# A change to a kernel

A Trainium2 kernel in raw Bass. Each change is traced through the code before it is run; then its result is given, and at the end why.

## The inputs

From the reference program:

~~~python
D_MODEL = 1024
BATCH = 1
SEQ = 1024
DEPTH = 2
N_MIXERS = 2
HEAD_DIM = 64
ROPE_THETA = 500000.0
ROT_DIM = HEAD_DIM // 4
DIL_GROUPS = ((128, 1), (512, 4), (2048, 16))
DIL_HEADS = 4
N_DIL_HEADS = len(DIL_GROUPS) * DIL_HEADS
DIL_WIDTH = N_DIL_HEADS * HEAD_DIM
WIN_BLOCK = 64
MEM_LEN = 256
MEM_HEADS = 4
MEM_WIDTH = MEM_HEADS * HEAD_DIM
MLA_HEADS = 8
MLA_NOPE = 64
MLA_ROPE = 32
MLA_V = 64
Q_LORA = 256
KV_LORA = 128
MLA_Q_BLOCK = 128
N_GROUPS = 4
EXPERTS_PER_GROUP = 8
N_EXPERTS = N_GROUPS * EXPERTS_PER_GROUP
TOP_K = 2
D_EXPERT = 512
MOE_BLOCK = 128
LN_EPS = 1e-5
RMS_EPS = 1e-6
NEG_INF = -1e30
ALPHA = (2 * DEPTH) ** 0.25
BETA = (8 * DEPTH) ** -0.25
N_A_LAYERS = (DEPTH + 1) // 2
N_B_LAYERS = DEPTH // 2
A_IN_WIDTH = 3 * DIL_WIDTH + MEM_WIDTH
B_IN_WIDTH = Q_LORA + KV_LORA + MLA_ROPE + MEM_WIDTH
A_OUT_IN = DIL_HEADS * HEAD_DIM + MEM_WIDTH
B_OUT_IN = MLA_HEADS * MLA_V + MEM_WIDTH
kernel_name = "hybrid_dilated_mla_hmoe_encoder"
def setup_inputs(seed: int = 0) -> dict:
    key = jax.random.key(seed)
    ks = iter(jax.random.split(key, 32))
    def nrm(shape, scale):
        return jax.random.normal(next(ks), shape, jnp.float32) * scale
    D = D_MODEL
    return {
        "x": nrm((BATCH, SEQ, D), 1.0),
        "mem": nrm((BATCH, MEM_LEN, D), 1.0),
        "a_w_in": nrm((N_A_LAYERS, D, A_IN_WIDTH), D ** -0.5),
        "a_w_out": nrm((N_A_LAYERS, A_OUT_IN, D), A_OUT_IN ** -0.5 * BETA),
        "b_w_in": nrm((N_B_LAYERS, D, B_IN_WIDTH), D ** -0.5),
        "b_q_norm": 1.0 + nrm((N_B_LAYERS, Q_LORA), 0.02),
        "b_w_qb": nrm((N_B_LAYERS, Q_LORA, MLA_HEADS * (MLA_NOPE + MLA_ROPE)), Q_LORA ** -0.5),
        "b_kv_norm": 1.0 + nrm((N_B_LAYERS, KV_LORA), 0.02),
        "b_w_kvb": nrm((N_B_LAYERS, KV_LORA, MLA_HEADS * (MLA_NOPE + MLA_V)), KV_LORA ** -0.5),
        "b_w_out": nrm((N_B_LAYERS, B_OUT_IN, D), B_OUT_IN ** -0.5 * BETA),
        "mem_w_kv": nrm((DEPTH, D, 2 * MEM_WIDTH), D ** -0.5),
        "ln_mix_g": 1.0 + nrm((DEPTH, D), 0.02),
        "ln_mix_b": nrm((DEPTH, D), 0.02),
        "ln_ffn_g": 1.0 + nrm((DEPTH, D), 0.02),
        "ln_ffn_b": nrm((DEPTH, D), 0.02),
        "router_w_grp": nrm((DEPTH, D, N_GROUPS), D ** -0.5),
        "router_b_grp": nrm((DEPTH, N_GROUPS), 0.01),
        "router_w_exp": nrm((DEPTH, D, N_EXPERTS), D ** -0.5),
        "router_b_exp": nrm((DEPTH, N_EXPERTS), 0.01),
        "exp_w_gate": nrm((DEPTH, N_EXPERTS, D, D_EXPERT), D ** -0.5),
        "exp_w_up": nrm((DEPTH, N_EXPERTS, D, D_EXPERT), D ** -0.5),
        "exp_w_down": nrm((DEPTH, N_EXPERTS, D_EXPERT, D), D_EXPERT ** -0.5 * BETA),
    }
def setup_inputs(seed=0):
    import zlib
    import numpy as np
    out = dict(_drawn_inputs(seed))
    spreads = {}
    factors = {'b_q_norm': 8.0, 'b_kv_norm': 8.0, 'router_b_grp': 7.754, 'router_b_exp': 7.27}
    for name, (base, spread) in spreads.items():
        noise = np.random.default_rng([zlib.crc32(name.encode()), seed]).standard_normal(out[name].shape)
        drawn = base * np.exp(spread * noise) if base else spread * noise
        out[name] = __import__('jax').numpy.asarray(drawn.astype(out[name].dtype))
    for name, factor in factors.items():
        out[name] = (out[name] * factor).astype(out[name].dtype)
    return out
~~~

## The kernel

This version passes the check below. Parts that the changes do not touch are left out, as marked.

~~~python
import numpy as np
from contextlib import ExitStack
import concourse.bass as bass
from concourse import mybir
F32 = mybir.dt.float32
I32 = mybir.dt.int32
ALU = mybir.AluOpType
ACT = mybir.ActivationFunctionType
AX = mybir.AxisListType
P = 128
D = 1024
S = 1024
DEPTH = 2
KT = D // P
TT = S // P
HALF = 512
DH = 64
DIL_GROUPS = ((128, 1), (512, 4), (2048, 16))
NG = len(DIL_GROUPS)
GH = 4
GW = GH * DH
PADW = S + 2 * DH
MEM = 256
# ... lines 24 to 38 left out
WIDE, NARROW = 64, 32
CAP = WIDE + NARROW
# ... lines 41 to 45 left out
VW = GH * DV
OSTR = VW + GH
PART = 4096
def build(nc, io):
    with ExitStack() as ctx:
        def sb(name, shape, dt=F32):
            return ctx.enter_context(nc.sbuf_tensor(name, shape, dt))
        def sem(name):
            return ctx.enter_context(nc.semaphore(name))
# ... lines 55 to 57 left out
        km_t = sb("mem_keys_t", [P, 2, MEM])
        v_mem = sb("mem_values", [P, 2, VW])
        ln_gb = sb("ln_gb", [P, 2, D])
# ... lines 61 to 69 left out
        mean_var = sb("ln_mean_var", [P, TT, 2])
        std = sb("ln_std", [P, TT])
        rstd = sb("ln_rstd", [P, TT, 2])
# ... lines 73 to 87 left out
        ps = ctx.enter_context(nc.psum_tensor("banks", [P, 8, HALF], F32))
# ... lines 89 to 97 left out
        def by_head(v):
            return v.rearrange("p a (h c) -> p a h c", c=DV)
        def ring_at(kb, *shape):
            return at(kb, *shape, base=ring)
        X = at(0, TT, D)
# ... lines 103 to 116 left out
        mem_w = [at(0, KT, 2 * GW), ring_at(48, KT, 2 * GW)]
        mem_t = [at(16, KT, MEM), ring_at(64, KT, MEM)]
# ... lines 119 to 136 left out
        xs = at(32, 2, D)
        xs_t = [at(40, KT, CAP), at(44, KT, CAP)]
# ... lines 139 to 141 left out
        ys = at(56, 2, D)
# ... lines 143 to 147 left out
        slot_d = [nc.dram_tensor(f"overflow_rows_{l}", [SLOTS + CAP, 2], I32).ap() for l in range(DEPTH)]
        y_d = [nc.dram_tensor(f"expert_out_{l}", [2 * S, D], F32).ap() for l in range(DEPTH)]
        consts_in = sem("consts_in")
        infos_in = sem("infos_in")
        zeroed = sem("zeroed")
# ... lines 153 to 158 stand in the diff
        mem_kv_dve = sem("mem_kv_dve")
        x_in = [sem("x_in0"), sem("x_in1")]
        x_rest_in = [sem("x_rest_in0"), sem("x_rest_in1")]
        w_in = [sem("w_in0"), sem("w_in1")]
# ... lines 163 to 204 left out
        rs_step = sem("rstd_step")
        rs_done = sem("rstd_done")
        norm_done = sem("norm_done")
# ... lines 208 to 213 stand in the diff
        xt_dve = sem("xt_dve")
        r_ps = sem("router_ps")
        r_out = sem("router_out")
# ... lines 217 to 239 left out
        y_act = sem("y_act")
        y_dve = sem("y_dve")
        ys_out = [sem("ys_out0"), sem("ys_out1")]
# ... lines 243 to 258 left out
        lat_scaled = sem("lat_scaled")
        lat_ps = sem("lat_ps")
        lat_t = sem("lat_t")
        head_act = sem("head_act")
# ... lines 263 to 269 stand in the diff
            eng.sem_inc(fenced, 1)
        LAYER_UNITS = [NG * TT + TT, MLA_H * TT + TT]
        unit0 = {(0, g): g * TT for g in range(NG)}
# ... lines 273 to 288 left out
        def pipeline(eng, step, begun=False, before_last=None):
# ... lines 290 to 294 left out
            with eng.Fori(1, (TT - 2) // 2) as i:
# ... lines 296 to 299 left out
                before_last()
            step((0, TT), False, False, True)
        def straight(step, begun=False):
# ... lines 303 to 310 stand in the diff
        def plus(v, k):
            return (v[0], v[1] + k)
        def idx(v):
            return 2 * v[0] + v[1]
        def early(v, n):
            return isinstance(v[0], int) and idx(v) < n
# ... lines 317 to 320 left out
        def kv_of(layer, g):
            return (km_t, v_mem, qm_t) if g == "mem" else (k_t, v_a, q_t)
# ... lines 323 to 376 left out
        before = at(52, TT + 1, NE)
        hot_ids = at(48, 2, TT, 2, NE)
        hot_slot = at(56, 2, TT, CAP)
        @block.sync
# ... lines 381 to 388 stand in the diff
                if g == 1:
                    sp.wait_ge(mem_proj, 1)
                if g == 2:
                    sp.wait_ge(dve_full, 8)
                    sp.wait_ge(act_full, 13)
                w = io["a_w_in"][0].rearrange("(k p) n -> p k n", p=P)
                def weights(j):
                    return sp.dma_start(w_a[b][:, j], w[:, :, j * NG * GW + g * GW:j * NG * GW + (g + 1) * GW])
                src = io["x_t"][g].rearrange("(k p) n -> p k n", p=P)
                first = DH + HALF
                weights(0).then_inc(w_in[b], 16)
# ... lines 400 to 403 left out
                if g == 0:
                    sp.wait_ge(mem_proj, 1)
                    sp.dma_start(w_qm_a, w[:, :, 3 * NG * GW:]).then_inc(wqm_in, 16)
            def rope_loads(g):
                if g > 0:
                    sp.wait_ge(probs_t, g * TT)
                sp.dma_start(rope_a, io["rope_a"][g].rearrange("c p n -> p c n")).then_inc(rope_in, 16)
            def mask_load(m, b, units=0):
                if units > 0:
                    sp.wait_ge(masked, units)
                sp.dma_start(masked_by[:, b], io["masks"][m]).then_inc(mask_in[b], 16)
# ... lines 415 to 433 left out
            sp.dma_start(ident[:], io["ident"]).then_inc(consts_in, 16)
            sp.dma_start(tri[:], io["tri"]).then_inc(consts_in, 16)
            sp.dma_start(infos[:], io["infos"]).then_inc(infos_in, 16)
            mask_load(0, 0)
            mask_load(1, 1)
            for l in range(DEPTH):
                sp.dma_start(slot_d[l], io["nowhere"]).then_inc(slots_cleared, 16)
# ... lines 441 to 461 left out
            sp.dma_start(X, io["x"].rearrange("(t p) d -> p t d", p=P)).then_inc(x_res_in, 16)
            sp.dma_start(w_out[0], io["a_w_out"][0].rearrange("(k p) n -> p k n", p=P)).then_inc(wout_in, 16)
            def gb_loads(i, names, l):
                if i > 0:
                    sp.wait_ge(x_ready, i * (TT - 1))
                    sp.wait_ge(x_last, i)
                for c, n in enumerate(names):
                    sp.dma_start(ln_gb[:, c], io[n][l:l + 1].to_broadcast([P, D])).then_inc(gb_in, 16)
            def router_loads(l):
# ... lines 471 to 473 left out
                sp.dma_start(w_router[:, :, 0:N_GRP], io["router_w_grp"][l].rearrange("(k p) n -> p k n", p=P)).then_inc(router_in, 16)
# ... lines 475 to 485 left out
            def expert_phase(l):
# ... lines 487 to 518 left out
                if l == 1:
                    sp.wait_ge(ov[0]["xs"], 16)
                sp.dma_start(over_idx[0:CAP], slot_d[l][0:CAP]).then_inc(o["idx"], 16)
# ... lines 522 to 529 left out
                with sp.If(n_over > 0):
                    with sp.Fori(0, n_over) as j:
                        e = sp.value_load(over_i[0:1, bass.ds(j, 1)], min_val=0, max_val=NE - 1)
                        sp.wait_ge(gu_ps, NE * (l + 1) - (l == 1))
                        for m in range(2):
                            sp.dma_start(part_rows(OVER_SLOTS[l][m]), part_src(l, m, e)).then_inc(o["w_in"], 16)
                        sp.wait_ge(down_ps, NE * (l + 1) - (l == 1))
                        sp.dma_start(part_rows(OVER_SLOTS[l][2]), part_src(l, 2, e)).then_inc(o["w_in"], 16)
                        sp.wait_ge(o["out"], 16 * j + 16)
                        sp.dma_start(over_idx[0:CAP], slot_d[l][bass.ds(j * CAP + CAP, CAP)]).then_inc(o["idx"], 16)
# ... lines 540 to 542 left out
                for b in range(2):
                    sp.wait_ge(ys_out[b], 256 * (l + 1))
# ... lines 545 to 556 left out
            sp.dma_start(w_v, io["b_w_kvb"][0].rearrange("p (h c) -> p h c", c=2 * DH)[:, :, DH:]).then_inc(b_in, 16)
            sp.dma_start(rope_b[DH:QKB], io["rope_b"].rearrange("c p n -> p c n")).then_inc(b_in, 16)
            sp.dma_start(rms_g[:], io["b_norms"]).then_inc(b_in, 16)
            def head_weights(h, hb, first):
# ... lines 561 to 563 left out
                sp.dma_start(w_q_head[:, hb], io["b_w_qb"][0].rearrange("(k p) n -> p k n", p=P)[:, :, bass.ds(h * QKB, QKB)]).then_inc(hw_in[hb], 16)
                sp.dma_start(w_k_head[:, hb], io["b_w_kvb"][0][:, bass.ds(h * 2 * DH, DH)]).then_inc(hw_in[hb], 16)
# ... lines 566 to 570 left out
            sp.dma_start(w_out[1], io["b_w_out"][0].rearrange("(k p) n -> p k n", p=P)).then_inc(wout_in, 16)
# ... lines 572 to 576 left out
            for t in range(TT):
                wait_tokens(sp, 3, t)
                sp.dma_start(io["out"][t * P:(t + 1) * P], X[:, t]).then_inc(out_stored, 16)
            sp.wait_ge(out_stored, 16 * TT)
        @block.gpsimd
        def _(pool):
# ... lines 583 to 586 left out
            for v in (v_a, v_mem[:]):
                last = nc.gpsimd.memset(by_head(v)[:, :, :, DH:], 1.0)
# ... lines 589 to 599 left out
            def norm_scale(i, store_to=None):
                pool.wait_ge(gb_in, 32 * (i + 1))
                for t in range(TT):
                    n = i * (TT - 1) + t + 1
# ... lines 604 to 611 stand in the diff
            def experts(l):
                pool.wait_ge(r_ps, TT * (l + 1))
                nc.gpsimd.memset(xs[:], 0.0).then_inc(zeroed, 1)
# ... lines 615 to 621 left out
                def gather(e, n, b, first=False):
# ... lines 623 to 625 left out
                    nc.gpsimd.tensor_copy(g_idx[0:CAP, b:b + 1], idx_all[0:CAP, 0, bass.ds(e, 1)]).then_inc(idx_set, 1)
                    pool.wait_ge(idx_set, gathers_copy(e))
                    fence(pool)
                    pool.indirect_dma_start(xs[0:CAP, b], None, x1_d[l][:, :],
                                            bass.IndirectOffsetOnAxis(ap=g_idx[0:CAP, b:b + 1], axis=0),
                                            bounds_check=S - 1, oob_is_err=False).then_inc(xs_in[b], 16)
                def scatter(e, n, b, first=False):
                    if not first:
                        pool.wait_ge(ys_out[b], 16 * n)
                    nc.gpsimd.tensor_copy(s_idx[0:CAP, b:b + 1], idx_all[0:CAP, 1, bass.ds(e, 1)]).then_inc(idx_set, 1)
                    pool.wait_ge(idx_set, scatters_copy(e))
                    pool.wait_ge(y_act, 2 * n + b + 1)
                    pool.wait_ge(y_dve, 2 * n + b + 1)
                    fence(pool)
                    pool.indirect_dma_start(y_d[l][:, :], bass.IndirectOffsetOnAxis(ap=s_idx[0:CAP, b:b + 1], axis=0),
                                            ys[0:CAP, b], None, bounds_check=2 * S - 1, oob_is_err=False).then_inc(ys_out[b], 16)
# ... lines 642 to 657 left out
                for t in range(TT):
                    for k in range(2):
                        pool.indirect_dma_start(slot_d[l][:, :], bass.IndirectOffsetOnAxis(ap=slots_i[:, t, k:k + 1], axis=0),
                                                infos[:, t, k, :], None, bounds_check=SLOTS - 1, oob_is_err=False).then_inc(o["slots"], 16)
                scatter(NE - 4, n0 + NE // 2 - 2, 0)
                def over_gather(n):
                    pool.wait_ge(o["idx"], 16 * n + 16)
                    fence(pool)
                    pool.indirect_dma_start(xs[0:CAP, 0], None, x1_d[l][:, :],
                                            bass.IndirectOffsetOnAxis(ap=over_idx[0:CAP, 0:1], axis=0),
                                            bounds_check=S - 1, oob_is_err=False).then_inc(o["xs"], 16)
# ... lines 669 to 671 left out
                    scatter(e, n0 + e // 2, e % 2)
                pool.wait_ge(o["xs"], 16)
                n_over = pool.value_load(over_i[0:1, NOVER:NOVER + 1], min_val=0, max_val=NOVER)
# ... lines 675 to 680 stand in the diff
                        over_gather(j + 1)
                        pool.wait_ge(o["xs"], 16 * j + 32)
                        fence(pool)
# ... lines 684 to 693 left out
            norm_scale(3)
        @block.tensor
        def _(pe):
# ... lines 697 to 710 stand in the diff
                n = na[0]
                if n >= 2:
                    pe.wait_ge(act_free, n - 1)
                for k, (l_, r_) in enumerate(products):
                    last = mm(ps[:, 4 + n % 2, 0:cols], l_, r_, k == 0, k == len(products) - 1)
                last.then_inc(act_full, 1)
                na[0] += 1
            def for_dve(products):
# ... lines 719 to 721 left out
                for k, (l_, r_) in enumerate(products):
                    last = mm(ps[:, n % 4, :], l_, r_, k == 0, k == KT - 1)
                last.then_inc(dve_full, 1)
                nd[0] += 1
            def group_projection(g):
                b = g % 2
                uses = g // 2 + 1
                pe.wait_ge(w_in[b], 16 * uses)
# ... lines 730 to 732 left out
                for n, (j, h) in enumerate(QK_ORDER):
                    if n == 2:
                        pe.wait_ge(x_rest_in[b], 32 * uses)
                    c0 = DH + h * HALF
                    for_dve([(w_a[b][:, j // 2, k, (j % 2) * P:(j % 2 + 1) * P], x_t[b][:, k, c0:c0 + HALF]) for k in range(KT)])
                pe.wait_ge(wv_in[b], 16 * uses)
                for t in range(9 if g == 0 else 8):
                    if g > 0 and t == 7:
                        attention_step(0, g)((0, -1), True, False, False)
                    c0 = t * P + (0 if g == 0 else DH)
                    for_act(GW, [(x_t[b][:, k, c0:c0 + P], w_a[b][:, 2, k]) for k in range(KT)])
                if g == 0:
                    pe.wait_ge(wqm_in, 16)
                    for j in range(2):
                        for h in range(2):
                            if j == 1 and h == 1:
                                attention_step(0, g)((0, -1), True, False, False)
                            c0 = DH + h * HALF
                            for_act(HALF, [(w_qm_a[:, k, j * P:(j + 1) * P], x_t[b][:, k, c0:c0 + HALF]) for k in range(KT)])
            def attention_step(layer, g):
                keys, vals, queries = kv_of(layer, g)
                u0 = unit0[(layer, g)]
                def step(v, ahead, now, behind):
                    if ahead:
# ... lines 757 to 764 left out
                        if u0 > 0 or not early(w, 2):
                            pe.wait_ge(probs, u0 + idx(w) - 1)
# ... lines 767 to 799 left out
            def group_attention(layer, g):
# ... lines 801 to 804 left out
                else:
                    pe.wait_ge(mem_kv_act, layer + 1)
                    pe.wait_ge(mem_kv_dve, layer + 1)
# ... lines 808 to 907 left out
            def experts(l):
# ... lines 909 to 927 left out
                def down_of(e, n, b):
                    pe.wait_ge(ht_out, n0 + e + 1)
                    if not (isinstance(e, int) and n0 + e == 0):
                        pe.wait_ge(y_act, n0 + e)
# ... lines 932 to 953 left out
                pe.wait_ge(y_act, n0 + NE)
# ... lines 955 to 957 left out
                with pe.If(n_over > 0):
                    with pe.Fori(0, n_over) as j:
                        pe.wait_ge(o["xs"], 16 * j + 16)
                        row_transposes(0).then_inc(o["pe_steps"], 1)
                        pe.wait_ge(o["w_in"], 48 * j + 48)
                        pe.wait_ge(o["dve_steps"], 4 * j + 1)
                        gate_up([part_view(OVER_SLOTS[l][m]) for m in range(2)], xs_t[0]).then_inc(o["pe_steps"], 1)
                        pe.wait_ge(o["dve_steps"], 4 * j + 2)
                        hidden_transposes().then_inc(o["pe_steps"], 1)
# ... lines 967 to 972 stand in the diff
                pe.nop()
            def expert_sums():
                pe.wait_ge(diag_done, 1)
                for t in range(TT):
# ... lines 977 to 979 left out
                    for h in range(2):
                        for k in range(2):
                            last = mm(ps[:, 2 * (t % 4) + h], gate_diag[:, t, k], y_all[:, t, k, h * HALF:(h + 1) * HALF], k == 0, k == 1)
                    last.then_inc(sum_ps, 1)
            def token_latents(t):
# ... lines 985 to 988 left out
                for_act(LAT, [(XT[:, k, t * P:(t + 1) * P], w_in_b[:, k, 0:LAT]) for k in range(KT)])
# ... lines 990 to 1005 left out
            def head_projection(h, j):
# ... lines 1007 to 1017 left out
                elif j == 2:
                    for half in range(2):
                        mm(ps[half * DH:(half + 1) * DH, 7, :], w_k_head[:, hb],
                           ckv_t[:, half * HALF:(half + 1) * HALF]).then_inc(head_ps, 1)
# ... lines 1022 to 1090 left out
            pe.wait_ge(mem_kv_act, 2)
            pe.wait_ge(mem_kv_dve, 2)
# ... lines 1093 to 1105 left out
        def _(act):
            na = [0]
            def copy_out(dst):
                n = na[0]
                act.wait_ge(act_full, n + 1)
                src = ps[:, 4 + n % 2, 0:dst.shape[-1]]
                nc.scalar.copy(dst, src).then_inc(act_free, 1)
# ... lines 1113 to 1119 stand in the diff
                for t in range(9 if g == 0 else 8):
                    n = na[0]
                    act.wait_ge(act_full, n + 1)
                    nc.scalar.copy(by_head(v_a)[:, t, :, 0:DH], ps[:, 4 + n % 2, 0:GW].rearrange("p (h c) -> p h c", h=GH)).then_inc(act_free, 1)
                    na[0] += 1
                if g == 0:
                    for j in range(2):
                        for h in range(2):
                            copy_out(qm_t[:, j, h * HALF:(h + 1) * HALF])
            def group_attention(layer, g):
# ... lines 1130 to 1132 left out
                def step(v, ahead, now, behind):
                    if now:
                        u = u0 + idx(v)
# ... lines 1136 to 1139 left out
                        if nch == 2:
                            nc.scalar.copy(prob_t[:, b, 0:HALF], ps[:, 4]).then_inc(pt_act, 1)
# ... lines 1142 to 1153 left out
                    if behind and g != "mem":
                        x = plus(v, -1)
                        b = x[1] % 2
                        act.wait_ge(pv, u0 + idx(x) + 1)
                        if not (g == 0 and early(x, 2)):
                            act.wait_ge(o_stored[b], STORED0[g] + STORED_PER[g] * after(x, b))
                        nc.scalar.copy(o_stage[:, b, 0:VW], ps[:, 6 + b, 0:VW]).then_inc(o_out, 1)
# ... lines 1161 to 1164 left out
            def std_and_norm(i, t):
                n = i * TT + t + 1
                act.wait_ge(mv_done, n)
                nc.scalar.activation(std[:, t:t + 1], mean_var[:, t, 1:2], ACT.Sqrt, bias=eps[:, 0:1]).then_inc(sd_done, 1)
                act.wait_ge(rs_done, n)
                nc.scalar.activation(X[:, t], X[:, t], ACT.Identity, bias=rstd[:, t, 1:2], scale=rstd[:, t, 0:1]).then_inc(norm_done, 1)
            def token_copies(i, t):
                n = i * TT + t + 1
                act.wait_ge(xt_ps, n)
                nc.scalar.copy(XT[:, 0:4, t * P:(t + 1) * P], ps[:, 6].rearrange("p (a b) -> p a b", a=4)).then_inc(xt_act, 1)
            def out_projection(l):
                def mix_copy(t):
# ... lines 1177 to 1180 left out
                    nc.scalar.copy(mix_t[:, t % 2, 0:n].rearrange("p a b -> p (a b)"), ps[:, 4, 0:n * P]).then_inc(mixt_act, 1)
# ... lines 1182 to 1189 left out
            def routing(l):
# ... lines 1191 to 1196 left out
                nc.scalar.activation(X, X, ACT.Copy, scale=ALPHA).then_inc(x_scaled, 1)
            def silu():
                both = ps[:, 2:4].rearrange("p a b -> p (a b)")[:, 0:6 * P].rearrange("p (c u n) -> p c u n", c=3, u=2)
                return nc.scalar.activation(sil, both[:, :, 0], ACT.Silu)
            def experts(l):
                n0 = NE * l
                r0 = RING_USES * l
                def silu_of(e):
                    act.wait_ge(gu_ps, n0 + e + 1)
                    silu().then_inc(silu_done, 1)
                def rows_out(e, b, n):
                    act.wait_ge(down_ps, n0 + e + 1)
                    if not (isinstance(n, int) and n == 0):
                        act.wait_ge(ys_out[b], 16 * n)
                    for g in range(2):
                        nc.scalar.copy(ys[WIDE:CAP, b, g * 256:(g + 1) * 256], ps[NARROW * g:NARROW * g + NARROW, 7, 0:256])
                    nc.scalar.copy(ys[0:WIDE, b, 0:HALF], ps[0:WIDE, 6]).then_inc(y_act, 1)
# ... lines 1214 to 1216 left out
                        silu_of(2 * i + 1 + b)
                        rows_out(2 * i + b, b, r0 + i)
                silu_of(NE - 1)
                for b in range(2):
                    rows_out(NE - 2 + b, b, r0 + NE // 2 - 1)
                o = ov[l]
                act.wait_ge(over_done, l + 1)
                n_over = act.value_load(over_i[0:1, NOVER:NOVER + 1], min_val=0, max_val=NOVER)
                with act.If(n_over > 0):
# ... lines 1226 to 1231 stand in the diff
            def raw_latents(t):
                n = na[0]
                act.wait_ge(act_full, n + 1)
# ... lines 1235 to 1237 left out
                for c, (lo, hi) in enumerate(((0, QL), (QL, QL + KVL))):
                    nc.scalar.activation(square[:, t % 2, lo:hi], ps[:, bank, lo:hi], ACT.Square, accum_out=rms_ss[:, t, c:c + 1])
                nc.scalar.copy(latent[:, t], ps[:, bank, 0:LAT]).then_inc(act_free, 1)
                na[0] += 1
            def latent_norms():
                act.wait_ge(act_free, PC["B"][0] + TT)
                for c, width in enumerate((QL, KVL)):
                    last = nc.scalar.activation(rms_ss[:, :, c], rms_ss[:, :, c], ACT.Sqrt, bias=eps[:, 1:2], scale=1.0 / width)
                last.then_inc(rms_std, 1)
                for j in range(2):
                    for h in range(2):
                        copy_out(qm_t[:, j, h * HALF:(h + 1) * HALF])
                act.wait_ge(b_in, 48)
                for t in range(TT):
# ... lines 1252 to 1256 left out
                    nc.scalar.copy(k_rot[DH:QKB, t * P:(t + 1) * P], ps[DH:QKB, bank + 1, 0:P]).then_inc(lat_t, 1)
                for t in range(TT):
                    copy_out(v_b[:, t])
            def head_copy(h, j):
# ... lines 1261 to 1264 left out
                half = j - 2 if j > 2 else 0
                nc.scalar.copy(dst, ps[half * DH:(half + 1) * DH, 7]).then_inc(head_act, 1)
            def latent_attention():
# ... lines 1268 to 1279 left out
                def turned(u, hd):
# ... lines 1281 to 1283 left out
                    nc.scalar.copy(prob_t[:, hd, 0:HALF], ps[:, 4]).then_inc(pt_act, 1)
# ... lines 1285 to 1324 left out
        def _(dve):
# ... lines 1326 to 1330 left out
                return link
            merge_link = chain(mstep, [0])
            route_link = chain(rstep, [0])
# ... lines 1334 to 1340 stand in the diff
                dve.wait_ge(rope_in, 16 * (g + 1))
                if g > 0:
                    dve.wait_ge(scores, g * TT)
                    dve.wait_ge(pv, g * TT)
                for m, (j, h) in enumerate(QK_ORDER):
# ... lines 1346 to 1348 left out
                    cols = slice(h * HALF, (h + 1) * HALF)
                    dve.wait_ge(dve_full, n + 1)
                    nc.vector.stream_shuffle(rope_tmp[:, 2 * b], bank, swap_a).then_inc(rope_a_s, 1)
                    nc.vector.tensor_tensor(rope_tmp[:, 2 * b + 1], bank, rope_a[:, 0, cols], ALU.mult).then_inc(rope_b_s, 1)
                    dve.wait_ge(rope_a_s, n + 1)
                    nc.vector.tensor_tensor(rope_tmp[:, 2 * b], rope_tmp[:, 2 * b], rope_a[:, 1, cols], ALU.mult).then_inc(rope_c_s, 1)
                    dve.wait_ge(rope_b_s, n + 1)
                    dve.wait_ge(rope_c_s, n + 1)
                    dst = q_t[:, j, cols] if j < 2 else k_t[:, j - 2, DH + h * HALF:DH + (h + 1) * HALF]
                    nc.vector.tensor_tensor(dst, rope_tmp[:, 2 * b], rope_tmp[:, 2 * b + 1], ALU.add).then_inc(dve_free, 1)
            def group_attention(layer, g):
# ... lines 1360 to 1362 left out
                def step(v, ahead, now, behind):
                    if ahead:
# ... lines 1365 to 1385 left out
                        dve.wait_ge(masked, staged0[(layer, g)] + idx(x) + 1)
                        nc.vector.tensor_scalar(neg_max[:, b], stat[:, b, 0], -SCALE_A, None, ALU.mult).then_inc(max_ready, 1)
                    if now:
# ... lines 1389 to 1393 left out
                        if nch == 2:
                            nc.vector.tensor_copy(prob_t[:, b, HALF:], ps[:, 5]).then_inc(pt_dve, 1)
# ... lines 1396 to 1398 left out
                    if behind and g == "mem":
                        x = plus(v, -1)
                        b = x[1] % 2
                        dve.wait_ge(pv, u0 + idx(x) + 1)
                        sums = ps[:, 6 + b, 0:VW].rearrange("p (h c) -> p h c", h=GH)
                        nc.vector.reciprocal(recip_den[:, b].rearrange("p (h a) -> p h a", a=1), sums[:, :, DH:]).then_inc(den_ready, 1)
                        dve.wait_ge(den_ready, DEN0[layer] + idx(x) + 1)
                        off = GW if layer == 0 else 0
                        nc.vector.tensor_tensor(
                            mix[layer][:, bass.ds(idx(x), 1), off:off + GW].rearrange("p a (h c) -> p (a h) c", h=GH),
                            sums[:, :, 0:DH],
                            recip_den[:, b].rearrange("p (h a) -> p h a", a=1).to_broadcast([P, GH, DH]), ALU.mult).then_inc(o_out, 1)
# ... lines 1411 to 1434 left out
            def merge():
                for t in range(TT):
                    for g in range(NG):
                        o = part(t, g)
                        wt = merge_e[:, t, g].rearrange("p (h a) -> p h a", a=1).to_broadcast([P, GH, DH])
                        last = nc.vector.tensor_tensor(o, o, wt, ALU.mult)
                    merge_link(last)
                    m2 = mix[0][:, t, 0:GW].rearrange("p (h c) -> p h c", h=GH)
                    merge_link(nc.vector.tensor_tensor(m2, part(t, 0), part(t, 1), ALU.add))
                    nc.vector.tensor_tensor(m2, m2, part(t, 2), ALU.add).then_inc(mix_done, 1)
            def tile_stats(i, t):
                n = i * TT + t
                dve.wait_ge(z_done, n + 1)
                for h in range(2):
                    last = nc.vector.bn_stats(stats[:, t % 2, h], X[:, t, h * HALF:(h + 1) * HALF])
                last.then_inc(st_done, 1)
                dve.wait_ge(st_done, n + 1)
                nc.vector.bn_aggr(mean_var[:, t], stats[:, t % 2]).then_inc(mv_done, 1)
# ... lines 1453 to 1460 stand in the diff
                dve.wait_ge(norm_done, (i + 1) * TT)
                nc.vector.tensor_tensor(X[:, t], X[:, t], ln_gb[:, 0], ALU.mult).then_inc(last_gmul, 1)
                dve.wait_ge(last_gmul, i + 1)
                nc.vector.tensor_tensor(X[:, t], X[:, t], ln_gb[:, 1], ALU.add).then_inc(x_last, 1)
# ... lines 1465 to 1468 left out
            def out_projection(l):
# ... lines 1470 to 1473 left out
                for t in range(TT + 3):
                    if t >= 3:
                        token_copies(i, t - 3)
                    if t < TT:
                        dve.wait_ge(y_ps, l * TT + t + 1)
                        nc.vector.scalar_tensor_tensor(out=X[:, t], in0=X[:, t], scalar=ALPHA,
                                                       in1=ps[:, 2 * (t % 2):2 * (t % 2) + 2].rearrange("p a b -> p (a b)"),
                                                       op0=ALU.mult, op1=ALU.add).then_inc(z_done, 1)
                    if t >= 3:
                        dve.wait_ge(r_ps, l * TT + t - 2)
                        nc.vector.tensor_tensor(logits[:, t - 3], ps[:, 5, 256:256 + NR], b_router[:], ALU.add).then_inc(r_out, 1)
# ... lines 1485 to 1490 left out
            def routing(l):
# ... lines 1492 to 1532 left out
                for k in range(2):
                    V.tensor_tensor(hot_slot[:, k], bc(rank[:, k], CAP),
                                    T_SLOT.rearrange("p (a n) -> p a n", a=1).to_broadcast([P, TT, CAP]), ALU.is_equal).then_inc(index_hot, 1)
# ... lines 1536 to 1544 left out
                V.tensor_scalar(idx_all[0:CAP].rearrange("p c e -> p (c e)"), ps[0:CAP, 2, 0:2 * NE], float(NOWHERE), None, ALU.add).then_inc(route_done, 1)
            def overflow_plan(l):
# ... lines 1547 to 1570 left out
                V.tensor_scalar(slots_i[:].rearrange("p t k -> p k t"), over_slot, float(-CAP), None, ALU.add).then_inc(over_done, 1)
            def experts(l):
# ... lines 1573 to 1584 left out
                def wide_out(b, g):
                    return V.tensor_copy(ys[0:WIDE, b, g * HALF:(g + 1) * HALF], ps[WIDE * g:WIDE * g + WIDE, 6])
# ... lines 1587 to 1596 left out
                def rows_out(e, b, n):
                    dve.wait_ge(down_ps, n0 + e + 1)
                    if not (isinstance(n, int) and n == 0):
                        dve.wait_ge(ys_out[b], 16 * n)
                    for g in range(2, 4):
                        narrow_out(b, g)
                    wide_out(b, 1).then_inc(y_dve, 1)
# ... lines 1604 to 1627 left out
                for b in range(2):
                    dve.wait_ge(ys_out[b], 16 * 16 * (l + 1))
                dve.wait_ge(over_done, l + 1)
                n_over = dve.value_load(over_i[0:1, NOVER:NOVER + 1], min_val=0, max_val=NOVER)
                with dve.If(n_over > 0):
                    with dve.Fori(0, n_over) as j:
                        dve.wait_ge(o["pe_steps"], 4 * j + 1)
                        rows_copy(0).then_inc(o["dve_steps"], 1)
                        dve.wait_ge(o["pe_steps"], 4 * j + 2)
                        dve.wait_ge(o["silu"], j + 1)
                        gated().then_inc(o["dve_steps"], 1)
# ... lines 1639 to 1647 stand in the diff
                dve.nop()
            def expert_sum(t, b):
                nc.vector.scalar_tensor_tensor(out=X[:, t], in0=y_in[:, b, 0], scalar=gates[:, t, 0:1], in1=X[:, t],
                                               op0=ALU.mult, op1=ALU.add).then_inc(fz, 1)
                dve.wait_ge(fz, t + 1)
                nc.vector.scalar_tensor_tensor(out=X[:, t], in0=y_in[:, b, 1], scalar=gates[:, t, 1:2], in1=X[:, t],
                                               op0=ALU.mult, op1=ALU.add).then_inc(z_done, 1)
            def combine(l):
                i = 2 * l + 1
                dve.wait_ge(x_scaled, l + 1)
                for t in range(TT + 3):
                    if t < TT:
                        b = t % 2
                        if l == 1:
                            dve.wait_ge(sum_ps, t + 1)
                            nc.vector.tensor_tensor(X[:, t], X[:, t], ps[:, 2 * (t % 4):2 * (t % 4) + 2].rearrange("p a b -> p (a b)"),
                                                    ALU.add).then_inc(z_done, 1)
# ... lines 1665 to 1668 left out
                        if l == 0 and t == 0:
                            mem_values(1)
                    if 1 <= t < TT + 1:
# ... lines 1672 to 1677 stand in the diff
                V = nc.vector
                dve.wait_ge(rms_std, 1)
                V.reciprocal(rms_ss[:], rms_ss[:]).then_inc(rms_r, 1)
                dve.wait_ge(rms_r, 1)
                for t in range(TT):
                    V.tensor_scalar(latent[:, t, 0:QL], latent[:, t, 0:QL], rms_ss[:, t, 0:1], None, ALU.mult)
                    V.tensor_scalar(latent[:, t, QL:QL + KVL], latent[:, t, QL:QL + KVL], rms_ss[:, t, 1:2], None, ALU.mult).then_inc(lat_scaled, 1)
                dve.wait_ge(lat_t, TT)
                dve.wait_ge(b_in, 48)
                rows = slice(DH, QKB)
                step = chain(k_rot_step, [0])
                for h in range(2):
                    cols = slice(h * HALF, (h + 1) * HALF)
                    step(V.stream_shuffle(rope_tmp_b[rows, 0], k_rot[rows, cols], swap_b))
                    step(V.tensor_tensor(rope_tmp_b[rows, 0], rope_tmp_b[rows, 0], rope_b[rows, 1, cols], ALU.mult))
                    step(V.tensor_tensor(rope_tmp_b[rows, 1], k_rot[rows, cols], rope_b[rows, 0, cols], ALU.mult))
# ... lines 1694 to 1697 left out
            def head_rope(h, j):
# ... lines 1699 to 1705 left out
                V.tensor_tensor(rope_tmp_b[rows, 1], ps[rows, 7], rope_b[rows, 0, cols], ALU.mult).then_inc(hr_b, 1)
                dve.wait_ge(hr_a, n)
                V.tensor_tensor(rope_tmp_b[rows, 0], rope_tmp_b[rows, 0], rope_b[rows, 1, cols], ALU.mult).then_inc(hr_c, 1)
                dve.wait_ge(hr_b, n)
                dve.wait_ge(hr_c, n)
                V.tensor_tensor(q_heads[h % 4][rows, cols], rope_tmp_b[rows, 0], rope_tmp_b[rows, 1], ALU.add).then_inc(head_dve, 1)
            def latent_attention():
# ... lines 1713 to 1717 left out
                def maximum(u, hd):
                    n = 2 * u + hd
                    dve.wait_ge(scores, u0 + n + 1)
                    V.tensor_reduce(stat[:, hd, 0, 0:1], ps[:, 2 * hd:2 * hd + 2].rearrange("p a b -> p (a b)"), AX.X, ALU.max).then_inc(row_max, 1)
                    dve.wait_ge(row_max, n + 1)
                    V.tensor_scalar(neg_max[:, hd, 0:1], stat[:, hd, 0, 0:1], -SCALE_B, None, ALU.mult).then_inc(max_ready, 1)
                def turned(u, hd):
                    dve.wait_ge(probs_t, u0 + 2 * u + hd + 1)
                    dve.wait_ge(pv, u0 + 2 * u)
                    V.tensor_copy(prob_t[:, hd, HALF:], ps[:, 5]).then_inc(pt_dve, 1)
# ... lines 1728 to 1730 left out
                for u in range(PAIR_UNITS):
# ... lines 1732 to 1745 left out
                    V.tensor_tensor(mla_t[:, m, t * P:(t + 1) * P], ps[:, 6, 0:P], recip_t[:], ALU.mult).then_inc(o_out, 2)
# ... lines 1747 to 1821 left out
def kernel(**inputs):
# ... lines 1823 to 1837 left out
    io, arrays = {}, {}
    for n, v in a.items():
        arrays[f"in_{n}"] = v
        io[n] = nc.dram_tensor(f"in_{n}", v.shape, mybir.dt.from_np(v.dtype), kind="ExternalInput").ap()
    io["out"] = nc.dram_tensor("out_x", (S, D), F32, kind="ExternalOutput").ap()
# ... lines 1843 to 1845 left out
~~~

## The check

Each version is built for the chip and then run in the instruction-level simulator with its race detector on. The run must end, and the outputs must be finite and agree with the reference within bounds. A version can fail by a data race, a semaphore race, a deadlock, NaN or inf, wrong values, a read of memory that it has not written, or a refusal by the build. The simulator fills memory that was never written with NaN and refuses most reads of bytes that still belong to an earlier tile.

## Change 1, to the kernel above

~~~diff
--- before.py
+++ after.py
@@ -153,6 +153,7 @@
         fenced = sem("fenced")
         slots_cleared = sem("slots_cleared")
         mem_in = sem("mem_in")
+        mem_rest_in = sem("mem_rest_in")
         mem_v_in = sem("mem_value_weights_in")
         mem_proj = sem("mem_proj")
         mem_kv_act = sem("mem_kv_act")
@@ -208,6 +209,7 @@
         gmul_done = sem("gmul_done")
         x_ready = sem("x_ready")
         x_last = sem("x_last_ready")
+        x_shifted = sem("x_shifted_by_dve")
         last_gmul = sem("last_gmul_done")
         xt_ps = sem("xt_ps")
         xt_act = sem("xt_act")
@@ -263,7 +265,7 @@
         head_dve = sem("head_dve")
         out_stored = sem("out_stored")
         ov = [{n: sem(f"ov{l}_{n}") for n in
-               ("w_in", "slots", "idx", "xs", "pe_steps", "silu", "dve_steps", "out")}
+               ("w_in", "slots", "idx", "xs", "pe_steps", "silu", "dve_steps", "y_act", "out")}
               for l in range(DEPTH)]
         block = ctx.enter_context(nc.Block())
         def fence(eng):
@@ -303,8 +305,13 @@
             for u in range(-1, TT + 1):
                 if u >= 0 or not begun:
                     step((0, u), u + 1 < TT, 0 <= u < TT, u >= 1)
+        SHIFT_ON_DVE = (1, 3, 5)
         def wait_tokens(eng, i, t):
-            if t < TT - 1:
+            if i == 3 and t in SHIFT_ON_DVE:
+                eng.wait_ge(x_shifted, SHIFT_ON_DVE.index(t) + 1)
+            elif i == 3 and t < TT - 1:
+                eng.wait_ge(x_ready, i * (TT - 1) + t + 1 - sum(o < t for o in SHIFT_ON_DVE))
+            elif t < TT - 1:
                 eng.wait_ge(x_ready, i * (TT - 1) + t + 1)
             else:
                 eng.wait_ge(x_last, i + 1)
@@ -381,8 +388,9 @@
         def _(sp):
             def mem_loads(l):
                 w = io["mem_w_kv"][l].rearrange("(k p) n -> p k n", p=P)
-                sp.dma_start(mem_t[l], io["mem_t"].rearrange("(k p) n -> p k n", p=P)).then_inc(mem_in, 16)
-                sp.dma_start(mem_w[l][:, :, 0:GW], w[:, :, 0:GW]).then_inc(mem_in, 16)
+                for ks, landed in ((slice(0, KT // 2), mem_in), (slice(KT // 2, KT), mem_rest_in)):
+                    sp.dma_start(mem_t[l][:, ks], io["mem_t"].rearrange("(k p) n -> p k n", p=P)[:, ks]).then_inc(landed, 16)
+                    sp.dma_start(mem_w[l][:, ks, 0:GW], w[:, ks, 0:GW]).then_inc(landed, 16)
                 sp.dma_start(mem_w[l][:, :, GW:], w[:, :, GW:]).then_inc(mem_v_in, 16)
             def group_loads(g):
                 b = g % 2
@@ -604,8 +612,9 @@
                     if t < TT - 1:
                         pool.wait_ge(norm_done, i * TT + t + 1)
                         nc.gpsimd.tensor_tensor(X[:, t], X[:, t], ln_gb[:, 0], ALU.mult).then_inc(gmul_done, 1)
-                        pool.wait_ge(gmul_done, n)
-                        nc.gpsimd.tensor_tensor(X[:, t], X[:, t], ln_gb[:, 1], ALU.add).then_inc(x_ready, 1)
+                        if not (i == 3 and t in SHIFT_ON_DVE):
+                            pool.wait_ge(gmul_done, n)
+                            nc.gpsimd.tensor_tensor(X[:, t], X[:, t], ln_gb[:, 1], ALU.add).then_inc(x_ready, 1)
                     if store_to is not None:
                         wait_tokens(pool, i, t)
                         pool.dma_start(store_to[t * P:(t + 1) * P], X[:, t]).then_inc(x1_stored, 16)
@@ -675,6 +684,7 @@
                 with pool.If(n_over > 0):
                     with pool.Fori(0, n_over) as j:
                         pool.wait_ge(o["dve_steps"], 4 * j + 4)
+                        pool.wait_ge(o["y_act"], j + 1)
                         fence(pool)
                         pool.indirect_dma_start(y_d[l][:, :], bass.IndirectOffsetOnAxis(ap=over_idx[0:CAP, 1:2], axis=0),
                                                 ys[0:CAP, 0], None, bounds_check=2 * S - 1, oob_is_err=False).then_inc(o["out"], 16)
@@ -697,14 +707,15 @@
             def mm(out, lhsT, rhs, start=True, stop=True):
                 return nc.tensor.matmul(out, lhsT, rhs, start=start, stop=stop)
             def mem_projection(l):
-                pe.wait_ge(mem_in, 32 * (l + 1))
-                for j in range(2):
-                    for k in range(KT):
-                        mm(ps[:, 6, j * MEM:(j + 1) * MEM], mem_w[l][:, k, j * P:(j + 1) * P], mem_t[l][:, k], k == 0, k == KT - 1)
+                for half, landed in enumerate((mem_in, mem_rest_in)):
+                    pe.wait_ge(landed, 32 * (l + 1))
+                    for j in range(2):
+                        for k in range(4 * half, 4 * half + 4):
+                            mm(ps[:, 6 + j, 0:MEM], mem_w[l][:, k, j * P:(j + 1) * P], mem_t[l][:, k], k == 0, k == KT - 1)
                 pe.wait_ge(mem_v_in, 16 * (l + 1))
                 for j in range(2):
                     for k in range(KT):
-                        last = mm(ps[:, 7, j * GW:(j + 1) * GW], mem_t[l][:, k, j * P:(j + 1) * P], mem_w[l][:, k, GW:], k == 0, k == KT - 1)
+                        last = mm(ps[:, 6 + j, MEM:MEM + GW], mem_t[l][:, k, j * P:(j + 1) * P], mem_w[l][:, k, GW:], k == 0, k == KT - 1)
                 last.then_inc(mem_proj, 1)
             na, nd = [0], [0]
             def for_act(cols, products):
@@ -967,6 +978,7 @@
                         pe.wait_ge(o["dve_steps"], 4 * j + 3)
                         down(part_view(OVER_SLOTS[l][2])).then_inc(o["pe_steps"], 1)
                         pe.wait_ge(o["dve_steps"], 4 * j + 4)
+                        pe.wait_ge(o["y_act"], j + 1)
                         fence(pe)
                 with pe.Else():
                     pe.nop()
@@ -1113,7 +1125,7 @@
                 na[0] += 1
             def mem_keys(l):
                 act.wait_ge(mem_proj, l + 1)
-                nc.scalar.copy(km_t[:], ps[:, 6].rearrange("p (a b) -> p a b", a=2)).then_inc(mem_kv_act, 1)
+                nc.scalar.copy(km_t[:], ps[:, 6:8, 0:MEM]).then_inc(mem_kv_act, 1)
             def group_values(g):
                 if g > 0:
                     act.wait_ge(pv, g * TT)
@@ -1226,6 +1238,10 @@
                     with act.Fori(0, n_over) as j:
                         act.wait_ge(o["pe_steps"], 4 * j + 2)
                         silu().then_inc(o["silu"], 1)
+                        act.wait_ge(o["pe_steps"], 4 * j + 4)
+                        for g in range(2):
+                            nc.scalar.copy(ys[WIDE:CAP, 0, g * 256:(g + 1) * 256], ps[NARROW * g:NARROW * g + NARROW, 7, 0:256])
+                        nc.scalar.copy(ys[0:WIDE, 0, 0:HALF], ps[0:WIDE, 6]).then_inc(o["y_act"], 1)
                 with act.Else():
                     act.nop()
                 act.nop()
@@ -1334,7 +1350,7 @@
             ln_link = chain(rs_step, [0])
             def mem_values(l):
                 dve.wait_ge(mem_proj, l + 1)
-                nc.vector.tensor_copy(by_head(v_mem[:])[:, :, :, 0:DH], ps[:, 7].rearrange("p (a h c) -> p a h c", a=2, h=GH)).then_inc(mem_kv_dve, 1)
+                nc.vector.tensor_copy(by_head(v_mem[:])[:, :, :, 0:DH], ps[:, 6:8, MEM:MEM + GW].rearrange("p a (h c) -> p a h c", h=GH)).then_inc(mem_kv_dve, 1)
             swap_a = [(i + 8) % 16 if i < 16 else i for i in range(32)]
             swap_b = [(i + 16) % 32 for i in range(32)]
             def group_rope(g):
@@ -1453,8 +1469,7 @@
             def tile_rstd(i, t):
                 dve.wait_ge(sd_done, i * TT + t + 1)
                 ln_link(nc.vector.reciprocal(rstd[:, t, 0:1], std[:, t:t + 1]))
-                nc.vector.scalar_tensor_tensor(out=rstd[:, t, 1:2], in0=mean_var[:, t, 0:1], scalar=-1.0, in1=rstd[:, t, 0:1],
-                                               op0=ALU.mult, op1=ALU.mult).then_inc(rs_done, 1)
+                nc.vector.tensor_scalar(rstd[:, t, 1:2], mean_var[:, t, 0:1], rstd[:, t, 0:1], -1.0, ALU.mult, ALU.mult).then_inc(rs_done, 1)
             def last_scale(i):
                 t = TT - 1
                 dve.wait_ge(gb_in, 32 * (i + 1))
@@ -1639,9 +1654,8 @@
                         dve.wait_ge(o["pe_steps"], 4 * j + 3)
                         hidden_copy().then_inc(o["dve_steps"], 1)
                         dve.wait_ge(o["pe_steps"], 4 * j + 4)
-                        for g in range(4):
+                        for g in range(2, 4):
                             narrow_out(0, g)
-                        wide_out(0, 0)
                         wide_out(0, 1).then_inc(o["dve_steps"], 1)
                 with dve.Else():
                     dve.nop()
@@ -1672,6 +1686,9 @@
                         tile_rstd(i, t - 1)
                     if t == TT:
                         last_scale(i)
+                    if l == 1 and t - 3 in SHIFT_ON_DVE:
+                        dve.wait_ge(gmul_done, i * (TT - 1) + t - 2)
+                        nc.vector.tensor_tensor(X[:, t - 3], X[:, t - 3], ln_gb[:, 1], ALU.add).then_inc(x_shifted, 1)
                     if l == 0 and t >= 3:
                         token_copies(i, t - 3)
             def latent_norms():
~~~

### Trace

1. The hunks in order.
- New semaphores `mem_rest_in`, `x_shifted`, and `o["y_act"]` per layer.
- `wait_tokens`: for `i == 3`, tiles 1, 3, 5 wait on `x_shifted`, the other tiles below 7 on a reduced `x_ready` count.
- `mem_loads`: `mem_t` and the key half of `mem_w` load in k halves 0:4 (`mem_in`) and 4:8 (`mem_rest_in`).
- `norm_scale`: for `i == 3` GpSimd skips the bias add of tiles 1, 3, 5.
- GpSimd overflow loop: waits `o["y_act"] >= j + 1` before the scatter of `ys[0:CAP, 0]`.
- `mem_projection`: keys go to `ps[:, 6 + j, 0:MEM]`, values to `ps[:, 6 + j, MEM:MEM + GW]`; before, keys filled bank 6 and values bank 7.
- PE overflow loop: waits `o["y_act"]`.
- `mem_keys` (ScalarE) reads `ps[:, 6:8, 0:MEM]`.
- ScalarE overflow loop: three copies from banks 7 and 6 into `ys[:, 0]`.
- `mem_values` (VectorE) reads `ps[:, 6:8, MEM:MEM + GW]`.
- `tile_rstd`: `tensor_scalar` replaces `scalar_tensor_tensor`.
- VectorE overflow loop: drops `narrow_out` g = 0, 1 and `wide_out(0, 0)`.
- `combine(1)`: VectorE adds `ln_gb[:, 1]` to tiles 1, 3, 5.

2. Do the split loads meet their waits? Per layer `mem_in` gets two DMAs, 32, and `mem_rest_in` two, 32. PE waits `32 * (l + 1)` on each: 32 for l = 0, 64 for l = 1, the full sum of the DMAs on that semaphore. Half 0 reads k = 0..3, the slices loaded under `mem_in`; half 1 reads k = 4..7. The value matmuls read `mem_t[l][:, k]` for all k after both waits and after `mem_v_in`. The counts agree.

3. Are the accumulation groups sound? Half 0: j = 0 starts at k = 0 in bank 6, j = 1 starts at k = 0 in bank 7. Half 1 adds k = 4..7 without start, stop at k = 7. The two open groups lie in different banks, so neither start clears the other's bits. The value group j = 0 then starts in bank 6, columns 256:512. The Trainium skill, "PSUM — Partial Sum Buffer", states that a first matmul clears the written-bits of the whole bank but leaves the data, and that matmuls complete in program order. The key groups are finished at that point and nothing accumulates on columns 0:256 again. Each output is 256 fp32, inside one 512-value bank. Keys and values both stand intact when `mem_proj` rises.

4. Shapes of the two readers. `km_t` is `[P, 2, 256]` and `ps[:, 6:8, 0:256]` is `[P, 2, 256]`, with index j equal to the bank. `ps[:, 6:8, 256:512]` rearranges to `[P, 2, 4, 64]`, matching `by_head(v_mem[:])[:, :, :, 0:DH]`. ScalarE and VectorE may read fp32 PSUM. Every byte read is written by the groups of step 3.

5. What orders the two readers against each other? ScalarE: `act.wait_ge(mem_proj, l + 1)`, then the copy from banks 6 and 7, all 128 partitions. VectorE: `dve.wait_ge(mem_proj, l + 1)`, then the copy from banks 6 and 7, all 128 partitions. Before the change ScalarE read bank 6 only and VectorE bank 7 only, so a shared trigger was harmless. Now both engines are released by the same increment, `last.then_inc(mem_proj, 1)`, onto the same two banks and all four quadrants. `mem_keys` does not wait on `mem_kv_dve`, and `mem_values` does not wait on `mem_kv_act`; the printed waits on those two semaphores are on PE only. The PSUM page cited in step 3 states that two different engines on one bank and quadrant collide, a ScalarE read against a VectorE read included, and also when the columns are disjoint. The call sites of `mem_keys(0)` and `mem_values(0)` are left out. The printed waits show the first memory projection early in the kernel: `sp.wait_ge(mem_proj, 1)` gates the `w_qm_a` load of g = 0 and the loads of g = 1. For l = 0 the printed bodies give each engine `mem_proj >= 1` as its only condition. For l = 1, `mem_values(1)` is called in `combine(0)` at t = 0 with the same single wait. The two reads of banks 6 and 7 are unordered: a PSUM bank conflict.

6. The shifted bias add, i = 3. GpSimd raises `gmul_done` for t = 0..6 to 22..28 (`n = 21 + t + 1`). `x_ready` stands at 21 after i = 2 and rises only for t = 0, 2, 4, 6, to 22, 23, 24, 25. `wait_tokens` asks 22 - 0 = 22, 24 - 1 = 23, 26 - 2 = 24, 28 - 3 = 25. These match. VectorE at loop t = 4, 6, 8 handles tiles 1, 3, 5 and waits `gmul_done >= 21 + t - 2` = 23, 25, 27, which is n for those tiles; `range(TT + 3)` reaches t = 10. `x_shifted` rises to 1, 2, 3, as the output stores expect. Is there a cycle? `gmul_done` 23 needs `norm_done` of tile 1, hence `rs_done` from `tile_rstd(3, 1)` at loop t = 2, earlier on VectorE; tile 5 needs loop t = 6, before t = 8. `ln_gb[:, 1]` is covered through GpSimd's `pool.wait_ge(gb_in, 32 * (i + 1))` ahead of the multiply. This place closes.

7. `tile_rstd`. The result is mean × rstd × (-1), the former product in another order. The pointer scalar `rstd[:, t, 0:1]` is fp32 in SBUF and is written by the reciprocal wrapped in `ln_link`; the body of `chain` is left out, but its use on `rs_step` precedes the new instruction.

8. Overflow rows. `pe_steps` reaches 4j + 4 after `down`. ScalarE then reads bank 7 partitions 0:32 and 32:64 and bank 6 partitions 0:64. VectorE reads bank 6 partitions 64:128 in `wide_out(0, 1)`; `narrow_out` is left out, and g = 2, 3 is the same split as in `rows_out`. The bank 6 quadrants differ. Writes to `ys` are columns 0:512 for ScalarE and 512:1024 for `wide_out(0, 1)`. The scatter and PE both wait `y_act >= j + 1`. Is `ys[:, 0]` free at trip j + 1? The previous scatter raises `o["out"]`; sp waits on it and loads `over_idx`, but PE's `o["xs"] >= 16j + 16` at trip j + 1 is met by `over_gather(j + 1)`, issued after that scatter, which is issue order only; lines 684 onward are left out. At j = 0 ScalarE has no `ys_out` wait of the kind VectorE holds (`16 * 16 * (l + 1)`); its last `rows_out` waits only for the earlier use of slot 0, and the scatter of expert NE - 2 comes after `over_gather(0)`. A second race is possible there if `n_over > 0`; `pe.wait_ge(o["dve_steps"], 4 * j + 1)` closes it, since VectorE passed its `ys_out` waits before that increment.

9. Weighing. Steps 2, 3, 4, 6 and 7 close, and step 8 leaves at most a late, data-dependent doubt for j ≥ 1. Step 5 is met first, at the layer 0 memory projection, and holds on every schedule: ScalarE and VectorE read banks 6 and 7 with nothing between them. The values themselves are formed correctly, so the run should stop on the bank conflict, unless the omitted call sites happen to order the two copies.

Verdict before the run: it fails with a data race (chance of passing: 24 in 100).

### Result

The version failed with a data race.

~~~text
PsumBankConflict: PSUM bank conflict (core 0): Activation READ(banks) and the earlier DVE READ(banks) both use PSUM bank 6, partitions 0-31, and nothing orders them: the earlier instruction is DVE instruction #1 and engine Activation is only synchronized with DVE instructions through #0.
Prior Instruction I-8916 : DVE TensorCopy wait:S[mem_proj]>=1 out=[dt.float32@mem_values_set:[[520, 128], [65, 8], [1, 64]]] in=[dt.float32@banks_set+3328:[[4096, 128], [512, 2], [1, 256]]]  update:S[mem_kv_dve]++1
Current Instruction I-7426 : ACT TensorCopy wait:S[mem_proj]>=1 out=[dt.float32@mem_keys_t_set:[[512, 128], [1, 512]]] in=[dt.float32@banks_set+3072:[[4096, 128], [512, 2], [1, 256]]]  update:S[mem_kv_act]++1
~~~

## Trying a fix

Step 5 found this. Activation's `mem_keys` read and DVE's `mem_values` read share bank 6, each released only by `mem_proj` >= 1. The repair tried here orders them; `mem_keys` should wait on `mem_kv_dve`, because DVE's copy is its instruction #1 and precedes the tile work of `combine(0)`.

~~~diff
--- before.py
+++ after.py
@@ -1126,4 +1126,5 @@
             def mem_keys(l):
                 act.wait_ge(mem_proj, l + 1)
+                act.wait_ge(mem_kv_dve, l + 1)
                 nc.scalar.copy(km_t[:], ps[:, 6:8, 0:MEM]).then_inc(mem_kv_act, 1)
             def group_values(g):
~~~

`mem_values` raises `mem_kv_dve` once per layer, so `l + 1` is the right count, and both banks are read one engine after the other. The new risk is a cycle at layer 1, if the left-out call of `mem_keys(1)` stands ahead of Activation work that DVE needs before `combine(0)`. That is unlikely, since the experts use banks 6 and 7 until then. A hidden fault in the overflow or final-norm parts remains possible. Chance of passing: 84 in 100.

The patched version passed the check.

The run confirms that `mem_kv_dve` orders the two reads without deadlock; the patched version was not run on a chip. The patch cures the fault and gives up the overlap of the two copies. The cause joins two calls: instruction #1 is `mem_values(0)`, while `mem_values(1)` stands inside `combine(0)`, under `if l == 0 and t == 0:`. The forecast guessed at the left-out call of `mem_keys(1)`. The pass covers the other hunks only together, on the inputs of the check.

## Why change 1 failed

The rule comes from the Trainium skill, "PSUM — Partial Sum Buffer": two engines on one bank and quadrant collide, read against read and at disjoint columns too. Before the change the waits were the same, but ScalarE read bank 6 and VectorE bank 7; the separate banks protected them. On a chip an overlap raises `PSUM_COLLISION`, and the readers mostly get wrong data (not run).

The trace in hindsight. The verdict before the run was right, and by the real cause: step 5 decided it. One step is false, though it does not change the verdict: step 8 calls the order of the scatter of trip j before trip j + 1 "issue order only". The printed lines order it by semaphores: sp waits `o["out"] >= 16 * j + 16` before the load that raises `o["idx"]` to 16j + 32, `over_gather(j + 1)` waits for that value, and PE at trip j + 1 waits for that gather's `o["xs"]`. Step 8's doubt on `ys[:, 0]` for j ≥ 1, repeated in step 9, is therefore closed by the printed code; no run shows whether a second overflow trip occurs.

Step 5 rested on the left-out call sites of `mem_keys(0)` and `mem_values(0)`; the message settles that they add no order. Step 7 rested on the left-out `chain`, step 8 on the left-out `narrow_out`. The patched version passed with both parts in place.

To carry over. When a change repacks matmul outputs so that one PSUM bank holds data for both ScalarE and VectorE, list bank and quadrant for each reader. Two readers that nothing orders, such as two released by the same semaphore, need separate banks or quadrants, or a wait between them; disjoint columns do not suffice. The same holds for reads and writes by any two of TensorE, ScalarE and VectorE.
